# Refined VectorE and TensorE timing in the build-time instruction scheduler, with retuned priorities, slot caps and job order

A Trainium2 kernel in Tile, reviewed for correctness before it was run.

## The reference

~~~python
import jax, jax.numpy as jnp
from jax import lax
import numpy as np
D_MODEL = 1024
BATCH = 1
SEQ = 512
DEPTH = 1
CHUNK = 64
Q_BLOCK = 128
EPS = 1e-6
MLA_HEADS = 8
MLA_NOPE = 64
MLA_ROPE = 32
MLA_V = 64
MLA_Q_RANK = 384
MLA_KV_RANK = 256
ROPE_BASE = 10000.0
MLA_WIDTH = MLA_HEADS * MLA_V
DSA_HEADS = 8
DSA_HEAD_DIM = 64
DSA_WIDTH = DSA_HEADS * DSA_HEAD_DIM
IDX_HEADS = 8
IDX_DIM = 32
TOPK_MAX = 256
REL_BUCKETS = 32
REL_MAX_DIST = 128
IN_SPLITS = (MLA_Q_RANK, MLA_KV_RANK, MLA_ROPE, MLA_WIDTH,
             DSA_WIDTH, DSA_WIDTH, DSA_WIDTH, DSA_WIDTH,
             IDX_HEADS * IDX_DIM, IDX_DIM, IDX_HEADS,
             D_MODEL, D_MODEL)
IN_TOTAL = sum(IN_SPLITS)
kernel_name = 'hybrid_mla_dsa_gated_parallel'
def rmsnorm(x, g):
    xf = x.astype(jnp.float32)
    y = xf * lax.rsqrt(jnp.mean(xf * xf, axis=-1, keepdims=True) + EPS)
    return (y * g.astype(jnp.float32)).astype(x.dtype)
def rope(x, pos):
    half = x.shape[-1] // 2
    freqs = ROPE_BASE ** (-jnp.arange(half, dtype=jnp.float32) / half)
    ang = pos.astype(jnp.float32)[:, None] * freqs[None, :]
    cos = jnp.cos(ang)[None, :, None, :].astype(x.dtype)
    sin = jnp.sin(ang)[None, :, None, :].astype(x.dtype)
    x1, x2 = x[..., :half], x[..., half:]
    return jnp.concatenate([x1 * cos - x2 * sin, x1 * sin + x2 * cos], axis=-1)
def t5_bucket(rel):
    nb = REL_BUCKETS // 2
    max_exact = nb // 2
    ret = (rel > 0).astype(jnp.int32) * nb
    n = jnp.abs(rel)
    nf = jnp.maximum(n, 1).astype(jnp.float32)
    large = max_exact + (jnp.log(nf / max_exact) / np.log(REL_MAX_DIST / max_exact)
                         * (nb - max_exact)).astype(jnp.int32)
    large = jnp.minimum(large, nb - 1)
    return ret + jnp.where(n < max_exact, n, large)
def to_blocks(a):
    return jnp.moveaxis(a.reshape((a.shape[0], -1, Q_BLOCK) + a.shape[2:]), 1, 0)
def from_blocks(a):
    a = jnp.moveaxis(a, 0, 1)
    return a.reshape((a.shape[0], -1) + a.shape[3:])
def mla_attention(q_nope, q_pe, k_nope, k_pe, v, pos):
    scale = (MLA_NOPE + MLA_ROPE) ** -0.5
    key_chunk = pos // CHUNK
    def block(args):
        qn, qp, qpos = args
        logits = (jnp.einsum('bqhd,bkhd->bhqk', qn, k_nope)
                  + jnp.einsum('bqhr,bkr->bhqk', qp, k_pe))
        logits = logits.astype(jnp.float32) * scale
        mask = key_chunk[None, :] <= (qpos // CHUNK)[:, None]
        logits = jnp.where(mask[None, None], logits, -jnp.inf)
        p = jax.nn.softmax(logits, axis=-1).astype(v.dtype)
        return jnp.einsum('bhqk,bkhd->bqhd', p, v)
    out = lax.map(block, (to_blocks(q_nope), to_blocks(q_pe), pos.reshape(-1, Q_BLOCK)))
    return from_blocks(out)
def dsa_attention(q, k, v, q_idx, k_idx, w_idx, rel_bias, pos, topk):
    scale = DSA_HEAD_DIM ** -0.5
    key_chunk = pos // CHUNK
    gather = jax.vmap(lambda src, ids: src[ids])
    def block(args):
        qb, qi, wi, qpos = args
        qchunk = qpos // CHUNK
        s = jnp.einsum('bqhd,bkd->bqhk', qi, k_idx).astype(jnp.float32) * (IDX_DIM ** -0.5)
        score = jnp.einsum('bqhk,bqh->bqk', jax.nn.relu(s),
                           wi.astype(jnp.float32) * (IDX_HEADS ** -0.5))
        admissible = key_chunk[None, :] <= qchunk[:, None]
        score = jnp.where(admissible[None], score, -jnp.inf)
        _, idx = lax.top_k(score, topk)
        valid = (idx // CHUNK) <= qchunk[None, :, None]
        k_sel = gather(k, idx)
        v_sel = gather(v, idx)
        logits = jnp.einsum('bqhd,bqkhd->bhqk', qb, k_sel).astype(jnp.float32) * scale
        bias = rel_bias[t5_bucket(idx - qpos[None, :, None])]
        logits = logits + jnp.transpose(bias, (0, 3, 1, 2)).astype(jnp.float32)
        logits = jnp.where(valid[:, None], logits, -jnp.inf)
        p = jax.nn.softmax(logits, axis=-1).astype(v.dtype)
        return jnp.einsum('bhqk,bqkhd->bqhd', p, v_sel)
    out = lax.map(block, (to_blocks(q), to_blocks(q_idx), to_blocks(w_idx),
                          pos.reshape(-1, Q_BLOCK)))
    return from_blocks(out)
def setup_inputs(seed: int = 0) -> dict:
    key = jax.random.key(seed)
    ks = jax.random.split(key, 13)
    def dense(k, shape):
        return jax.random.normal(k, shape, jnp.float32) * shape[-2] ** -0.5
    def gain(k, shape):
        return 1.0 + 0.05 * jax.random.normal(k, shape, jnp.float32)
    return {
        'x': jax.random.normal(ks[0], (BATCH, SEQ, D_MODEL), jnp.float32),
        'norm_g': gain(ks[1], (DEPTH, D_MODEL)),
        'w_in': dense(ks[2], (DEPTH, D_MODEL, IN_TOTAL)),
        'g_q_lat': gain(ks[3], (DEPTH, MLA_Q_RANK)),
        'w_uq': dense(ks[4], (DEPTH, MLA_Q_RANK, MLA_HEADS * (MLA_NOPE + MLA_ROPE))),
        'g_kv_lat': gain(ks[5], (DEPTH, MLA_KV_RANK)),
        'w_ukv': dense(ks[6], (DEPTH, MLA_KV_RANK, MLA_HEADS * (MLA_NOPE + MLA_V))),
        'w_o_a': dense(ks[7], (DEPTH, MLA_WIDTH, D_MODEL)),
        'w_o_b': dense(ks[8], (DEPTH, DSA_WIDTH, D_MODEL)),
        'w_out': dense(ks[9], (DEPTH, D_MODEL, D_MODEL)),
        'rel_bias': 0.5 * jax.random.normal(ks[10], (REL_BUCKETS, DSA_HEADS), jnp.float32),
        'final_g': gain(ks[11], (D_MODEL,)),
    }
def reference(x, norm_g, w_in, g_q_lat, w_uq, g_kv_lat, w_ukv, w_o_a, w_o_b, w_out,
              rel_bias, final_g):
    B, S, _ = x.shape
    pos = jnp.arange(S, dtype=jnp.int32)
    topk = min(TOPK_MAX, S // 4)
    cuts = np.cumsum(IN_SPLITS)[:-1].tolist()
    for l in range(DEPTH):
        h = rmsnorm(x, norm_g[l])
        (q_lat, c_kv, k_rope, z_a, q_b, k_b, v_b, z_b,
         q_idx, k_idx, w_idx, gate_a, gate_b) = jnp.split(h @ w_in[l], cuts, axis=-1)
        q = (rmsnorm(q_lat, g_q_lat[l]) @ w_uq[l]).reshape(B, S, MLA_HEADS, MLA_NOPE + MLA_ROPE)
        q_nope, q_pe = q[..., :MLA_NOPE], rope(q[..., MLA_NOPE:], pos)
        kv = (rmsnorm(c_kv, g_kv_lat[l]) @ w_ukv[l]).reshape(B, S, MLA_HEADS, MLA_NOPE + MLA_V)
        k_nope, v_a = kv[..., :MLA_NOPE], kv[..., MLA_NOPE:]
        k_pe = rope(k_rope[:, :, None, :], pos)[:, :, 0, :]
        y_a = mla_attention(q_nope, q_pe, k_nope, k_pe, v_a, pos).reshape(B, S, MLA_WIDTH)
        y_a = y_a * jax.nn.silu(z_a)
        y_b = dsa_attention(q_b.reshape(B, S, DSA_HEADS, DSA_HEAD_DIM),
                            k_b.reshape(B, S, DSA_HEADS, DSA_HEAD_DIM),
                            v_b.reshape(B, S, DSA_HEADS, DSA_HEAD_DIM),
                            q_idx.reshape(B, S, IDX_HEADS, IDX_DIM), k_idx, w_idx,
                            rel_bias, pos, topk).reshape(B, S, DSA_WIDTH)
        y_b = y_b * jax.nn.silu(z_b)
        merged = (jax.nn.sigmoid(gate_a) * (y_a @ w_o_a[l])
                  + jax.nn.sigmoid(gate_b) * (y_b @ w_o_b[l]))
        x = x + merged @ w_out[l]
    return rmsnorm(x, final_g)
_drawn_inputs = setup_inputs
def setup_inputs(seed=0):
    import zlib
    import numpy as np
    out = dict(_drawn_inputs(seed))
    spreads = {}
    factors = {'norm_g': 4.559, 'g_q_lat': 8.0, 'g_kv_lat': 8.0, 'rel_bias': 3.131}
    for name, (base, spread) in spreads.items():
        noise = np.random.default_rng([zlib.crc32(name.encode()), seed]).standard_normal(out[name].shape)
        drawn = base * np.exp(spread * noise) if base else spread * noise
        out[name] = __import__('jax').numpy.asarray(drawn.astype(out[name].dtype))
    for name, factor in factors.items():
        out[name] = (out[name] * factor).astype(out[name].dtype)
    return out
~~~

## The kernel before

This version passed the check below.

Parts that the change does not touch are left out, as marked.

~~~python
import math
import random
from contextlib import ExitStack
import numpy as np
import concourse.bass as bass
import concourse.tile as tile
from concourse import mybir
from concourse._compat import with_exitstack
F32 = mybir.dt.float32
I32 = mybir.dt.int32
F32R = mybir.dt.float32r
BF16 = mybir.dt.bfloat16
AF = mybir.ActivationFunctionType
ALU = mybir.AluOpType
AX = mybir.AxisListType
ET = mybir.EngineType
P = 128
S = 512
D = 1024
NK = D // P
NT = S // P
QR, KVR, RD, NOPE, VD, HD = 384, 256, 32, 64, 64, 64
NH = 8
MW = NH * VD
CHUNK = 64
TOPK = 128
EPS = 1e-6
OFF_Q, OFF_KV, OFF_KR, OFF_ZA, OFF_QB, OFF_KB, OFF_VB, OFF_ZB = 0, 384, 640, 672, 1184, 1696, 2208, 2720
OFF_QI, OFF_KI, OFF_WI, OFF_GA, OFF_GB = 3232, 3488, 3520, 3528, 4552
NREL = 640
MASK = -1e30
FILL = -3.0e38
MARK = -3.4e38
BIG = 2.0 ** 127
LOW = -(2.0 ** 126)
NSLOT = 78
NRAW = 4
class Buf:
    def __init__(self, tile, name):
        self.tile, self.name, self.w, self.r, self.written = tile, name, 0.0, 0.0, False
        self.by, self.reads, self.bank, self.kept, self.marks = None, {}, False, None, None
    def __getitem__(self, idx):
        return View(self, self.tile[idx])
    @property
    def all(self):
        return View(self, self.tile)
class Part(Buf):
    def __init__(self, whole, name):
        super().__init__(whole.tile, name)
        self.whole = whole
class Split:
    def __init__(self, whole, at):
        self.whole, self.at = whole, at
        self.low, self.high = Part(whole, whole.name + "l"), Part(whole, whole.name + "h")
    def __getitem__(self, idx):
        return (self.low if idx[1].start < self.at else self.high)[idx]
class View:
    def __init__(self, buf, ap):
        self.buf, self.ap = buf, ap
    def __getitem__(self, idx):
        return View(self.buf, self.ap[idx])
    @property
    def f(self):
        return View(self.buf, self.ap.bitcast(F32))
    def re(self, pattern, **kw):
        return View(self.buf, self.ap.rearrange(pattern, **kw))
    @property
    def n(self):
        n = 1
        for s in self.ap.shape[1:]:
            n *= s
        return n
class Step:
    abias = 0.0
    late = 0.0
    moves = 0.0
    pair = False
    pbias = None
    rush = 0.0
    def __init__(self, options, outs, ins):
        self.options, self.outs, self.ins = options, outs, ins
class Get:
    def __init__(self, pool, cls=None, cap=None):
        self.pool, self.cls, self.cap = pool, cls, cap
class Until:
    def __init__(self, cond):
        self.cond = cond
class Pool_:
    def __init__(self, bufs, fresh=None):
        self.free = list(bufs)
        self.used = {}
        self.fresh = fresh
    def give(self, req):
        if len(self.free) <= SPARE.get(req.cls, 0) or (req.cap is not None and self.used.get(req.cls, 0) >= req.cap):
            return None
        self.free.sort(key=lambda b: (getattr(b, "kept", None) != (req.cls if req.cls in ("lg", "pt") else None), max(b.w, b.r)))
        self.used[req.cls] = self.used.get(req.cls, 0) + 1
        b = self.free.pop(0)
        b.cls = req.cls
        b.home = self
        if self.fresh:
            b.tile, b.written = self.fresh(b, req.cls), False
        return b
def put(*bufs):
    for b in bufs:
        b.home.used[b.cls] -= 1
        b.home.free.append(b)
class Thread:
    def __init__(self, gen, prio):
        self.gen, self.prio, self.req, self.alive, self.off = gen, prio, None, True, 0.0
class Flow:
    @staticmethod
    def lat(src, dst):
        if src == dst or src == "SP" or src is None:
            return 0.0
        if dst == "PE":
            return TO_PE
        return {"PE": 0.2, "ACT": 0.14, "DVE": 0.12 if dst == "ACT" else 0.16, "POOL": 0.08}[src]
    def __init__(self, order):
        self.free = {"PE": 0.6, "ACT": 0.73, "DVE": 0.93, "POOL": 0.73, "SP": 0.73}
        self.hw, self.dma = 0.73, 0.0
        self.pbias = PEARLY
        self.port, self.holder, self.paired, self.pair = 0.0, None, 0.0, None
        self.order = order
        self.threads = []
    def spawn(self, gen, prio):
        t = Thread(gen, prio)
        self.threads.append(t)
        self.advance(t, None)
        return t
    def advance(self, t, value):
        t.off = JITTER * DRAWN.random()
        try:
            t.req = t.gen.send(value)
        except StopIteration:
            t.alive = False
            self.threads.remove(t)
    def start(self, step, eng):
        s = 0.0
        for b in step.ins:
            if not b.written and b not in step.outs:
                return math.inf
            s = max(s, b.w + (RAW_LAG.get(eng, 0.0) if b.by == eng else self.lat(b.by, eng)))
            if b.bank and eng != "PE":
                for e, r in b.reads.items():
                    if e != eng:
                        s = max(s, r + self.lat(e, eng))
        for b in step.outs:
            if not eng == b.by == "SP":
                s = max(s, b.w + self.lat(b.by, eng))
            for e, r in b.reads.items():
                s = max(s, r + self.lat(e, eng))
        self.due = max(self.free[eng], s + SETTLE.get(eng, 0.0))
        s = max(s, self.free[eng])
        if self.shares(step, eng):
            s = max(s, self.port)
            if FENCE and eng == "POOL":
                if s < self.paired + FENCE:
                    s = max(s, self.paired + 0.17)
        return s
    @staticmethod
    def shares(step, eng):
        return step.pair if eng == "DVE" else eng == "POOL" and bool(step.ins) and not step.moves
    def run(self, stop=None):
        while self.threads:
            if stop and stop():
                return
            moved = False
            for t in sorted(self.threads, key=lambda t: t.prio):
                if isinstance(t.req, Get):
                    b = t.req.pool.give(t.req)
                    if b is not None:
                        self.advance(t, b)
                        moved = True
                elif isinstance(t.req, Until) and t.req.cond():
                    self.advance(t, None)
                    moved = True
            if moved:
                continue
            best = None
            for t in self.threads:
                if isinstance(t.req, Step):
                    for i, (eng, dur, emit) in enumerate(t.req.options):
                        s = self.start(t.req, eng)
                        change = SWITCH * (self.shares(t.req, eng) and eng != self.holder and s < self.port + 0.01)
                        key = (max(s, self.due) + change + BIAS * t.prio + t.off + YIELD * self.shares(t.req, eng) * (eng == "POOL") - t.req.rush, t.prio)
                        if len(t.req.options) > 1:
                            fin = s + dur + {"POOL": self.pbias if t.req.pbias is None else t.req.pbias, "ACT": t.req.abias}.get(eng, 0.0)
                            cand = (fin, s, eng, dur, emit, key)
                        else:
                            cand = (0.0, s, eng, dur, emit, key)
                        if i == 0 or cand[0] < mine[0]:
                            mine = cand
                    if best is None or mine[5] < best[1][5]:
                        best = (t, mine)
            if best is None or best[1][1] == math.inf:
                raise RuntimeError("stuck: " + "; ".join(f"{t.gen.__name__}@{t.gen.gi_frame.f_lineno} {type(t.req).__name__} {getattr(t.req, 'cls', '')}" for t in self.threads))
            t, (_, s, eng, dur, emit, _) = best
            step = t.req
            step.made = emit()
            step.fenced = s < self.paired + FENCE
            if eng == "SP":
                self.free["SP"] = s + 0.05
                kind = 0 if step.ins and step.outs else 1 if step.outs else 2
                if s > 25.0:
                    at = max(self.hw, s)
                    self.hw = at + 0.59
                    self.dma = max(self.dma, at + 1.0) + dur * SLOWER[kind]
                    end = self.dma + LAND[kind] + step.late
                else:
                    self.hw = max(self.hw, s) + (0.475 if kind else 0.65)
                    self.dma = max(self.dma, self.hw + 0.65) + dur
                    end = self.dma + (1.5 if s < 0.77 or dur < 0.05 else 2.15 if s < 10.0 else 1.8 if s < 20.0 else 1.0) + step.late
            else:
                self.free[eng] = end = s + dur
                if self.shares(step, eng):
                    self.port, self.holder = end, eng
                    if eng == "DVE":
                        self.paired, self.pair = end, step.made
                    elif step.fenced and self.pair:
                        self.order(step.made, self.pair)
                if step.moves:
                    self.dma = max(self.dma, end + (1.0 if eng == "POOL" else 0.8)) + step.moves
                    end = self.dma + (1.5 if s < 0.77 or step.moves < 0.05 else 2.0 if s < 3.0 else 1.0) + step.late
            for b in step.ins:
                b.r = b.reads[eng] = max(b.r, end)
                if isinstance(b, Part):
                    b.whole.r = b.whole.reads[eng] = max(b.whole.r, end)
            for b in step.outs:
                b.w = max(b.w, end)
                b.written, b.by = True, eng
                if isinstance(b, Part):
                    b.whole.w, b.whole.written, b.whole.by = max(b.whole.w, end), True, eng
            self.advance(t, None)
RAW_LAG = {"DVE": 0.125, "POOL": 0.1, "ACT": 0.1}
PEARLY = -0.5
BIAS = 0.01
SETTLE = {}
YIELD = 0.15
SWITCH = 0.1
JITTER = 0
SEED = 1
DRAWN = random.Random(SEED)
TC_ARGS = {}
@with_exitstack
def tile_block(ctx: ExitStack, tc: tile.TileContext, a: dict, out: bass.AP, bias_dram: bass.AP):
    nc = tc.nc
    const = ctx.enter_context(tc.tile_pool(name="const", bufs=1))
    psum = ctx.enter_context(tc.tile_pool(name="psum", bufs=1, space=bass.MemoryType.PSUM))
    def behind(later, earlier):
        tc.add_manual_dep(later.ins, earlier.ins.name, mybir.DependencyInfo(
            mybir.DependencyClass.Sync, mybir.DependencyReason.DATA), reason="port")
    flow = Flow(behind)
    run, spawn = flow.run, flow.spawn
    ctx.enter_context(tc.manual_schedule(engines={ET.PE, ET.DVE, ET.Activation, ET.Pool, ET.SP}))
    def fixed(name, shape, dt=F32):
        return Buf(const.tile(shape, dt, name=name), name)
    slots = ctx.enter_context(tc.tile_pool(name="slots", bufs=1, reuse_waits="tile"))
    rounded = {"w", "wo", "xg", "h", "qs", "th", "lat", "op", "qpe", "ph", "last", "vv", "ys", "mg", "oh", "hs"}
    uid = [0]
    def fresh(b, cls):
        uid[0] += 1
        return slots.tile([P, S], F32R if cls in rounded else F32, tag=b.name, name=f"{b.name}_{cls}{uid[0]}", bufs=1)
    SB = Pool_([Buf(None, f"s{i}") for i in range(NSLOT + 8 - 2 * NRAW)], fresh)
    RAW = Pool_([fixed(f"raw{i}", [P, 1024]) for i in range(NRAW)])
    VV = Pool_([fixed(f"vv{i}", [P, 4, NT, P], F32R) for i in range(2)])
    QHI = Pool_([fixed(f"qhi{i}", [P, S], F32R) for i in range(4)])
    SMALL = Pool_([fixed(f"sm{i}", [P, 8]) for i in range(16)])
    PS = Pool_([Buf(psum.tile([P, 512], F32, name=f"ps{i}"), f"ps{i}") for i in range(8)])
    ps_bufs = set(id(b) for b in PS.free)
    for i, b in enumerate(PS.free):
        b.bank, b.kept, b.marks = True, (None, "pt", "lg")[max(i // 2 - 1, 0)], np.zeros((4, 512), bool)
    def spot(v):
        ap, whole = v.ap, v.buf.tile
        row = whole.ap[0][0]
        first, col = divmod(ap.offset - whole.offset, row)
        cols = np.array([col])
        for step, n in ap.ap[1:]:
            cols = (cols[:, None] + step * np.arange(n)[None, :]).ravel()
        return slice(first // 32, (first + ap.ap[0][1] + 31) // 32), cols
    def marked(v):
        rows, cols = spot(v)
        return v.buf.marks[rows, cols].all()
    def product_to(v, start):
        rows, cols = spot(v)
        if start:
            v.buf.marks[rows] = False
        v.buf.marks[rows, cols] = True
    def in_ps(v):
        return id(v.buf) in ps_bufs
    def slot(cls, cap=None):
        return Get(SB, cls, cap)
    def bank(cls):
        return Get(PS, cls, {"mm": 3, "lg": 2, "pt": 2, "pv": 1, "e": 6}.get(cls))
    def sc(x):
        return x.ap if isinstance(x, View) else x
    def bufs(*vs):
        return [v.buf for v in vs if isinstance(v, View)]
    def few(x):
        return 0.12 if x.ap.shape[0] < P else 0
    def act_opt(dst, src, func=AF.Copy, scale=None, bias=None, accum=None):
        t = (0.05 if in_ps(src) else 0.1) + 0.00083 * src.n + ((0.18 if in_ps(src) else 0.09) if accum is not None else 0) + (0.09 if isinstance(scale, View) else 0)
        t += (0.1 if isinstance(bias, View) and not in_ps(src) else 0) + few(src) + (0.075 if func == AF.Square else 0)
        def emit():
            if func == AF.Copy and scale is None:
                nc.scalar.copy(dst.ap, src.ap)
            else:
                kw = {}
                if scale is not None:
                    kw["scale"] = sc(scale)
                if bias is not None:
                    kw["bias"] = sc(bias)
                if accum is not None:
                    kw["accum_out"] = sc(accum)
                nc.scalar.activation(dst.ap, src.ap, func, **kw)
        return ("ACT", t, emit)
    def act(dst, src, func=AF.Copy, scale=None, bias=None, accum=None):
        step = Step([act_opt(dst, src, func, scale, bias, accum)], bufs(dst, accum), bufs(src, scale, bias))
        step.count = 2 if accum is not None else 1
        return step
    def rounded_by_dve(dst, src):
        step = Step([("DVE", 0.1 + 0.00052 * src.n, lambda: nc.vector.tensor_copy(dst.ap, src.ap))], bufs(dst), bufs(src))
        step.pair = True
        return step
    def soon(step):
        step.pbias = 0.0
        return step
    def late(step, product):
        step.pbias = 0.0 if product in EARLY else LATE
        return step
    def tt(dst, x, y, op, engs=("DVE",)):
        opts = []
        for e in engs:
            if e == "DVE":
                opts.append(("DVE", 0.07 + 0.00104 * x.n + few(x), lambda: nc.vector.tensor_tensor(dst.ap, x.ap, y.ap, op=op)))
            else:
                opts.append(("POOL", 0.15 + 0.0021 * x.n, lambda: nc.gpsimd.tensor_tensor(dst.ap, x.ap, y.ap, op=op)))
        step = Step(opts, bufs(dst), bufs(x, y))
        step.pair = not (in_ps(x) or in_ps(y))
        return step
    BOTH = ("DVE", "POOL")
    BOTH_SCALE = ("DVE", "ACT")
    def stt(dst, x, s, y, op0, op1):
        step = Step([("DVE", (0.13 if isinstance(s, View) else 0.07) + 0.00104 * x.n,
                      lambda: nc.vector.scalar_tensor_tensor(dst.ap, x.ap, sc(s), y.ap, op0=op0, op1=op1))],
                    bufs(dst), bufs(x, s, y))
        step.pair = not (in_ps(x) or in_ps(y))
        return step
    def ts(dst, x, s1, s2, op0, op1=None):
        t = 0.1 + (0.00104 if in_ps(x) else 0.00052) * x.n + few(x) + 0.03 * isinstance(s1, View)
        kw = {} if op1 is None else {"op1": op1}
        step = Step([("DVE", t, lambda: nc.vector.tensor_scalar(dst.ap, x.ap, sc(s1), s2, op0, **kw))],
                    bufs(dst), bufs(x, s1))
        step.pair = not in_ps(x) and x.n > 8
        return step
    def scale_by(dst, x, s, engs=BOTH):
        opts = []
        for e in engs:
            if e == "DVE":
                t = 0.13 + (0.00104 if in_ps(x) else 0.00052) * x.n
                opts.append((e, t, lambda: nc.vector.tensor_scalar(dst.ap, x.ap, s.ap, None, ALU.mult)))
            elif e == "POOL":
                opts.append((e, 0.25 + 0.00083 * x.n,
                             lambda: nc.gpsimd.tensor_scalar(dst.ap, x.ap, s.ap, 1.0, ALU.mult, ALU.mult)))
            else:
                opts.append(act_opt(dst, x, AF.Copy, s))
        step = Step(opts, bufs(dst), bufs(x, s))
        step.pair = not in_ps(x)
        return step
    def small_pow(dst, src, mul):
        yield Step([("ACT", 0.1, lambda: nc.scalar.activation(dst.ap, src.ap, AF.Copy, scale=mul, bias=EPS)),
                    ("DVE", 0.1, lambda: nc.vector.tensor_scalar(dst.ap, src.ap, mul, EPS, ALU.mult, ALU.add))],
                   bufs(dst), bufs(src))
        yield power(dst)
    def power(dst):
        w = dst.n
        step = Step([("POOL", 0.3 + 0.17 * w,
                      lambda: nc.gpsimd.tensor_tensor(dst.ap, dst.ap, neghalf.tile[:, :w], op=ALU.pow))],
                    bufs(dst), bufs(dst))
        step.rush = RUSH
        return step
    def lo_part(lo, x, hi, engs=BOTH):
        return tt(lo, x, hi.f, ALU.subtract, ("DVE",) if in_ps(x) else engs)
    def split_scaled(hi, lo, x, c):
        yield act(hi, x, AF.Copy, scale=c)
        yield stt(lo, x, c, hi.f, ALU.mult, ALU.subtract)
    def pe(time, outs, ins, emit, count=1):
        step = Step([("PE", time, emit)], bufs(*outs), bufs(*ins))
        step.count = count
        return step
    def stream(n):
        return max(0.0148 + n / 2400, 0.109) - 0.0015 * (n == 256)
    def mm(ps, pairs, start, stop, more=False):
        def emit():
# ... lines 395 to 397 left out
        n = pairs[0][1].n
        t = sum(0.0148 + n / 2400 if n == P and a[0] is b[0] else stream(n) for a, b in zip(pairs, pairs[1:] + [(None, None)]))
        return pe(t, [ps], [v for p in pairs for v in p], emit, len(pairs))
    def mm3(ps, w, x, start, stop, more=False):
        return mm(ps, [(w[0], x[0]), (w[0], x[1]), (w[1], x[0])], start, stop, more)
    def cut(pair, sl):
        return pair[0][:, sl], pair[1][:, sl]
    def turn(parts):
        def emit():
            for d, s in parts:
                product_to(d, True)
                nc.tensor.transpose(d.ap, s.ap, ident.tile)
        return pe(0.109 * len(parts), [d for d, _ in parts], [s for _, s in parts] + [ident.all], emit, len(parts))
    def dma(dst, src):
        d, s = (v.ap if isinstance(v, View) else v for v in (dst, src))
        n = 4
        for x in (dst.ap if isinstance(dst, View) else src.ap).shape:
            n *= x
        return Step([("SP", n / 360000.0, lambda: nc.sync.dma_start(d, s))], bufs(dst), bufs(src))
    def pool_dma(dst, src):
        s = src.ap if isinstance(src, View) else src
        step = Step([("POOL", 0.53, lambda: nc.gpsimd.dma_start(dst.ap, s))], bufs(dst), bufs(src))
        step.late = 0.0 if isinstance(src, View) else 2.5
        step.moves = 4.0 * dst.n * dst.ap.shape[0] / 360000
        yield step
    def pool_add(dst, src):
        step = Step([("POOL", 0.88, lambda: nc.gpsimd.dma_start(dst.ap, sc(src), accum_op=ALU.add))], bufs(dst), bufs(src, dst))
        step.late = ADDED
        step.moves = 8.0 * dst.n * dst.ap.shape[0] / 360000
# ... lines 427 to 430 left out
    def act_dma(dst, src):
        step = Step([("ACT", 0.06, lambda: nc.scalar.dma_start(dst.ap, src))], bufs(dst), [])
        step.moves = 4.0 * dst.n * dst.ap.shape[0] / 360000
        return step
    def act_dma_out(dst, src):
        step = Step([("ACT", 0.06, lambda: nc.scalar.dma_start(dst, src.ap))], [], bufs(src))
        step.moves = 4.0 * src.n * src.ap.shape[0] / 360000
        return step
    def backward(v):
        a = v.ap
        (row, col) = a.ap
        return View(v.buf, bass.AP(a.tensor, a.offset + (col[1] - 1) * col[0], [row, [-col[0], col[1]]]))
    def pool_dma_out(dst, src):
        step = Step([("POOL", 0.53, lambda: nc.gpsimd.dma_start(dst, src.ap))], [], bufs(src))
        step.moves = 4.0 * src.n * src.ap.shape[0] / 360000
        yield step
    def memset(eng, v, value):
        n = {"DVE": 0.01, "POOL": 0.03}[eng] + 0.0005 * v.n
        e = nc.vector if eng == "DVE" else nc.gpsimd
        return Step([(eng, n, lambda: e.memset(v.ap, value))], bufs(v), [])
    ident = fixed("ident", [P, P])
    normg = fixed("normg", [P, NK])
# ... lines 453 to 463 left out
    TOK = [slice(t * P, (t + 1) * P) for t in range(NT)]
    LO, HI = slice(0, 256), slice(256, 512)
    SCORED = slice(P, S)
    SWAP = [(k + 16) % 32 for k in range(32)]
# ... lines 468 to 484 left out
    def zeros(ps, t):
        z = zero.tile.bitcast(BF16)
        def emit():
            product_to(ps.all, True)
            nc.tensor.matmul(ps.tile.rearrange("p (a b) -> p a b", b=P), z,
                             z.rearrange("p (a b) -> p a b", a=1).to_broadcast([P, NT, P]), start=True, stop=True)
        return pe(t, [ps.all], [zero.all], emit)
    def setup_pool():
        yield memset("POOL", mask[0].all, 0.0)
# ... lines 494 to 507 left out
        yield act(kpe[0].all[64:68, :], raw.all[64:68, :])
        for q in list(QHI.free):
            yield from pool_dma(q.all.f[96:100, :], rounded_.all.f[0:4, :])
        put(raw, rounded_)
        done.add("rope")
    FIRST = -1
# ... lines 514 to 557 left out
    def x_squares():
        tiles = []
        def squares():
# ... lines 561 to 570 left out
            ps = yield bank("pv")
            yield turn([(ps[:, TOK[t]], View(rstd, rstd.tile[:, t : t + 1].to_broadcast([P, P]))) for t in range(NT)])
            r = yield slot("rbc")
            yield act(r.all.f, ps.all)
# ... lines 575 to 588 left out
    def split_w(raw, w, dst, key, cls="w", cap=None, release=False, early=False, added=False, high=None):
        hi = yield slot(cls, cap)
        lo = yield slot(cls, cap)
        yield rounded_by_dve(hi[:, :w], raw) if key == FIRST and early else act(hi[:, :w], raw)
        if high is not None:
            high[key] = hi
        def low():
            step = lo_part(lo[:, :w], raw, hi[:, :w])
            yield soon(step) if early else step
            if release:
                put(raw.buf)
            dst[key] = (hi, lo)
        if early:
# ... lines 602 to 632 left out
    def early_mm():
# ... lines 634 to 638 left out
        for k in range(NK):
# ... lines 640 to 642 left out
            if k == 0:
                for cw, cx in ((0, 0), (1, 0), (0, 1)):
                    for m in range(2):
                        yield mm(qi_ps[m][:, SCORED], [(w[m][cw], xk[cx])], not (cw or cx), False)
            else:
                for m in range(2):
# ... lines 649 to 831 left out
    def bits(v):
        return v.ap.bitcast(I32)
    def tiny(outs, ins, emit):
        step = Step([("DVE", 0.07, emit)], outs, ins)
        step.pair = len(ins) == 2
        return step
    def select_keys():
# ... lines 839 to 842 left out
        B, T, A, M, S, N = (x[:, n3] for x in (bound, trial, after, miss, total, need))
# ... lines 844 to 961 left out
    def multiplier():
        for job in jobs:
            if job.body:
                yield from job.body(job)
    def whole(pair):
        return pair[0].all, pair[1].all
    def proj(name, c, take, prio):
# ... lines 969 to 1324 left out
    SC_A = (NOPE + RD) ** -0.5
# ... lines 1326 to 1432 left out
    KEYS = Pool_([])
# ... lines 1434 to 1458 left out
    LAST = Pool_([])
    LOCK = Pool_([Buf(None, "lock")])
# ... lines 1461 to 1809 left out
    def out_job(product, c):
        h, g = {1: (0, 0), 2: (0, 1), 3: (1, 1), 4: (0, 1), 6: (0, 0)}.get(product, (0, 0))
        def prep(job):
            raw = [job.raw[:, 512 * i : 512 * i + 512] for i in range(2)]
# ... lines 1814 to 1854 left out
    def finish(t, half, c0, c1, ps, nth, how, keep=False):
        pieces = t == 1 and half == 1
        last = pieces and c0 > 0
        if pieces and not isinstance(xr[t, half], Split):
            xr[t, half] = Split(xr[t, half], 256)
        r = xr[t, half][:, c0:c1].f
        if (t, half) not in rg:
            rg[t, half] = None
            y = yield slot("rg")
            rg[t, half] = Split(y, 256) if pieces else y
        yield Until(lambda: rg[t, half] is not None)
        y = rg[t, half][:, c0:c1].f
        if how == "bank":
# ... lines 1868 to 1872 left out
        if not keep and how != "bank":
            put(ps)
        done.add(("read", t, nth))
        if last:
            yield Until(lambda: t in begun)
            rs = begun[t]
            step = Step([("DVE", 0.16 + 0.00104 * r.n, lambda: nc.vector.tensor_tensor_reduce(
                y.ap, r.ap, r.ap, op0=ALU.mult, op1=ALU.add, scale=1.0, scalar=rs.tile[:, 1:2],
                accum_out=rs.tile[:, 0:1]))], bufs(y) + [rs], bufs(r) + [rs])
            step.count = 2
            step.pair = True
# ... lines 1884 to 1887 left out
        spawn(square(t, r, nth), -5 if t == 1 else -1)
        yield soon(tt(y, r, fg[half].all.f[:, c0:c1], ALU.mult, ("DVE",) if pieces or how == "bank" else BOTH))
        if how == "bank":
            yield is_done(("sq", t, nth))
# ... lines 1892 to 1897 left out
    def scale_out(t, count):
# ... lines 1899 to 1910 left out
        if t == 1:
# ... lines 1912 to 1915 left out
            yield scale_by(x, x, rs[:, 0:1], ("DVE",))
            yield act_dma_out(out[TOK[t], 512:1024], rg[t, 1].whole.all.f)
            return
        for half in range(2):
# ... lines 1920 to 1926 left out
    def product(n, banks, left, cols, more=False, each=lambda i: ()):
        if n in TILEWISE:
            for i in range(2):
                for k in range(4):
                    yield Until(lambda: k in left and (n, k) in right)
                    x = cut(left[k], slice(cols + i * P, cols + i * P + P))
                    yield mm3(banks[i].all, x, whole(right[n, k]), k == 0 and not more, k == 3, more)
                    if i:
                        put(*right[n, k])
                yield from each(i)
            return
        for k in range(4):
            yield Until(lambda: k in left and (n, k) in right)
            for i in range(2):
                x = cut(left[k], slice(cols + i * P, cols + i * P + P))
                yield mm3(banks[i].all, x, whole(right[n, k]), k == 0 and not more, k == 3, more)
            put(*right[n, k])
    def z_parts(z, i):
        return [(z[1], 0, 256), (z[2], 256, 512)] if i else [(z[0], 0, 512)]
    def output():
# ... lines 1947 to 2027 left out
        for i in range(2):
            for ps, c0, c1 in z_parts(z, i):
                yield is_done(("read", 2 + i, 1 + (c0 > 0)), ("sum", i, 1))
                for k in range(4):
                    yield Until(lambda: k in left4 and (3, k) in right)
                    yield mm3(ps[:, c0:c1], tuple(q[:, i * P : i * P + P] for q in left4[k]), cut(right[3, k], slice(c0, c1)), False, k == 3, True)
                spawn(finish(i, 1, c0, c1, ps, 1 + (c0 > 0), "once"), -5 if i else 0)
            spawn(scale_out(i, 2 + i), -5 if i else 5)
    outs = [(p, c) for p, n in ((1, 2), (7, 4), (2, 2), (6, 2), (5, 4), (4, 2), (3, 2)) for c in range(n)]
    for item in QUEUE.split():
        kind, n = item[:2].lower(), item[2:]
        how = proj if item[0].islower() else lambda *tile: in_pairs(tile)
        if kind == "ga" or kind == "gb":
            gate("w_" + kind, int(n), how)
        elif kind == "za" or kind == "zb":
            silu2("w_" + kind, int(n), how)
        elif kind == "pe":
            qpe_job()
        elif kind == "ma":
            mla_job(int(n))
        elif item == "VB":
            values2()
        elif kind in ("va", "vb"):
            values(kind[1], int(n))
        elif kind == "sb":
            dsa_jobs(int(n), how)
        elif kind == "ou":
            out_job(*outs.pop(0))
    for m in range(2 * NK):
        branch_out("ab"[m // NK], m % NK)
        for _ in range(OUT_AT.count(m)):
            out_job(*outs.pop(0))
    for o in outs:
        out_job(*o)
    spawn(setup(), 0)
# ... lines 2063 to 2070 left out
    for i in range(1, NT):
        spawn(scores(i), PSCORE)
    spawn(bias_table(), 5)
    if KEPT:
# ... lines 2075 to 2083 left out
        spawn(lane("b", dsa_head, b), PHEAD + 1)
    for h in range(NH):
        spawn(dsa_base(h), 11 + 0.1 * h)
    for br in "ab":
        for j in range(4):
            spawn(y_gate(br, j), 8)
    spawn(input_sums(), PSUMS)
    if XOUT:
        spawn(fetch_held(), PSUMS - 1)
    spawn(fetch_gates(), 9)
    spawn(final_loads(), 20)
    spawn(output(), 15)
    run()
PSQ = 1.0
PSET = 2.0
NORM = ('DVE', 'POOL', 'ACT')
NORM_ABIAS = 0.0
NORM_B = ('DVE', 'ACT')
NORM_BIAS = 0
NWARM = 10
XAT = 3
QPOOL = 1
PHCAP = 7
WCAP = 10
TCAP = 5
PTOPK = 17.0
PSCORE = 8.0
PFILL = 12.0
PHEAD = 8.0
OUT_AT = (0, 1, 2, 4, 6, 8, 10)
ORDER = [0,1,2,3]
QUEUE = 'ga0 ga1 pe ma0 ga2 za0 va1 va0 ma1 ga3 za1 ma2 ga4 ga5 ma3 za2 za3 sb0 VB GA6 GA7 SB1 GB0 GB1 SB2 ZB0 ZB1 GB2 GB3 SB3 GB4 GB5 ZB2 ZB3 gb6 ou ou gb7 ou'
LATE = 0.75
EARLY = (1, 7, 2)
ADDED = 1.5
ADDW = ()
ADDP = ()
ADDV = ()
RUSH = 0.2
YBOTH = ((), (0, 1, 2))
BADD = 0
AHEAD = 0
FENCE = 3.0
APART = 2
YSA = 4
YSB = 5
TILEWISE = (4,)
START = 0
SEARCH = ()
BEHIND = (0, 0)
TURNED = ()
LASTS = {0: (("ACT",), ("ACT",)), 2: (("ACT", "DVE"), ("ACT",)), 3: (("ACT", "DVE"), ("ACT",))}
KEPT = 0
LAND = 1.5, 1.3, 1.4
SLOWER = 1.8, 1.13, 1.09
TO_PE = 0.19
KMOVED = 1
APIECE = 0
PSEARCH = 10.0
PLOW = 9.0
PREST = 11.0
SPARE = {'w': 3, 'wo': 6, 'sig': 3}
XOUT = 0
PSUMS = 5.0
PCAP = 12
BIAS_AT = ('a', 1)
NHELD = 3
ROCAP = 3
SUMS_AT = ('a', 4)
AWAY = (0, 1, 2, 3, 4, 5, 6, 7)
def _shape_constants():
    half = RD // 2
    freqs = (np.float32(10000.0) ** (-np.arange(half, dtype=np.float32) / np.float32(half))).astype(np.float32)
    ang = np.arange(S, dtype=np.float32)[:, None] * freqs[None, :]
    cos, sin = np.cos(ang).T.astype(np.float32), np.sin(ang).T.astype(np.float32)
    ropec = np.tile(np.concatenate([cos, cos], 0), (4, 1))
    ropes = np.tile(np.concatenate([-sin, sin], 0), (4, 1))
    rel = np.arange(-511, NREL - 511)
    n = np.abs(rel)
    nf = np.maximum(n, 1).astype(np.float32)
    large = 8 + (np.log(nf / np.float32(8)) / np.float32(np.log(16)) * np.float32(8)).astype(np.int32)
    bucket = (rel > 0) * 16 + np.where(n < 8, n, np.minimum(large, 15))
    onehot = (np.arange(32)[:, None] == bucket[None, :]).astype(np.float32)
    tile_of, half = np.arange(S) // P, np.arange(S) % P // CHUNK
    rows = np.arange(NT)[:, None] == tile_of[None, :]
    chunk = np.stack([rows * (half == 0), rows * (half == 1) * np.float32(MASK)]).astype(np.float32)
    return {"ident": np.eye(P, dtype=np.float32), "ropec": ropec, "ropes": ropes,
            "onehot": np.concatenate([onehot, onehot]), "chunk": chunk}
def _pack(w, kper):
    k, c = w.shape
    return np.ascontiguousarray(w.reshape(k // (P * kper), kper, P, c).transpose(0, 2, 1, 3).reshape(-1, P, kper * c))
def _tiles(w):
    return np.concatenate([_pack(w[:, c : c + P], w.shape[0] // P) for c in range(0, w.shape[1], P)], 0)
def _layout(x, norm_g, w_in, g_q_lat, w_uq, g_kv_lat, w_ukv, w_o_a, w_o_b, w_out, rel_bias, final_g):
    x, w, uq, ukv = x[0], w_in[0], w_uq[0], w_ukv[0]
    oa, ob, wo = w_o_a[0], w_o_b[0], w_out[0]
    d = {}
    d["x"] = np.ascontiguousarray(x)
# ... lines 2182 to 2202 left out
    d["w_o"] = np.concatenate([_tiles(oa), _tiles(ob)], 2)
    d["w_out"] = np.concatenate([_pack(wo[:, :512], 2), _pack(wo[:, 512:], 2)], 0)
    d["rel_bias"] = np.concatenate([rel_bias, rel_bias], 0)
    d["final_g"] = np.ascontiguousarray(final_g)
    d.update(_shape_constants())
    return {k: np.ascontiguousarray(v) for k, v in d.items()}
def kernel(**inputs):
    import concourse.bacc as _bacc
    from concourse.bass_utils import run_bass_kernel_spmd as _run
    arrays = _layout(**{k: np.asarray(v) for k, v in inputs.items()})
    nc = _bacc.Bacc("TRN2", target_bir_lowering=False, num_devices=1)
    aps = {k: nc.dram_tensor(k, v.shape, F32, kind="ExternalInput").ap() for k, v in arrays.items()}
    out = nc.dram_tensor("out", (S, D), F32, kind="ExternalOutput").ap()
    bias_dram = nc.dram_tensor("bias_scratch", (NH, P, NREL), F32, kind="Internal").ap()
# ... lines 2217 to 2221 left out
~~~

## The change

The kernel is emitted by a host-side list scheduler that predicts when each engine could start each step and emits the steps in that order. This change makes the prediction closer to the chip. VectorE pays a delay when an operand starts in a different 32-partition quadrant from the last one used in that memory, or when it overwrites what it has just read, and TensorE pays a small stall when it waits on another engine. The priorities, slot caps, job queue and output-weight positions are then retuned for the new model so that the emitted order is shorter end to end.

~~~diff
--- before.py
+++ after.py
@@ -64,8 +64,12 @@
         return View(self.buf, self.ap.bitcast(F32))
     def re(self, pattern, **kw):
         return View(self.buf, self.ap.rearrange(pattern, **kw))
     @property
+    def place(self):
+        whole = self.buf.tile
+        return self.buf.bank, (self.ap.offset - whole.offset) // (whole.ap[0][0] * 32)
+    @property
     def n(self):
         n = 1
         for s in self.ap.shape[1:]:
             n *= s
@@ -76,10 +80,18 @@
     moves = 0.0
     pair = False
     pbias = None
     rush = 0.0
+    at = None
     def __init__(self, options, outs, ins):
         self.options, self.outs, self.ins = options, outs, ins
+    def on(self, out, *ins):
+        self.at = out.place, [v.place for v in ins]
+        return self
+    def places(self):
+        if self.at:
+            return self.at
+        return (self.outs[0].bank, 0) if self.outs else None, [(b.bank, 0) for b in self.ins]
 class Get:
     def __init__(self, pool, cls=None, cap=None):
         self.pool, self.cls, self.cap = pool, cls, cap
 class Until:
@@ -122,8 +134,9 @@
         self.pbias = PEARLY
         self.port, self.holder, self.paired, self.pair = 0.0, None, 0.0, None
         self.order = order
         self.threads = []
+        self.read, self.write = {}, {}
     def spawn(self, gen, prio):
         t = Thread(gen, prio)
         self.threads.append(t)
         self.advance(t, None)
@@ -148,17 +161,33 @@
         for b in step.outs:
             if not eng == b.by == "SP":
                 s = max(s, b.w + self.lat(b.by, eng))
             for e, r in b.reads.items():
-                s = max(s, r + self.lat(e, eng))
+                s = max(s, r + (REREAD.get(eng, 0.0) if e == eng else self.lat(e, eng)))
         self.due = max(self.free[eng], s + SETTLE.get(eng, 0.0))
+        if eng == "PE":
+            others = max([b.w + self.lat(b.by, eng) for b in (*step.ins, *step.outs) if b.by != eng] +
+                         [r + self.lat(e, eng) for b in step.outs for e, r in b.reads.items() if e != eng], default=0.0)
+            s = max(s, self.free[eng]) + min(STALL, max(0.0, others - self.free[eng] + LEAD))
+            return s
         s = max(s, self.free[eng])
+        if eng == "DVE" and self.held(step):
+            s = max(s, self.free[eng] + HELD)
         if self.shares(step, eng):
             s = max(s, self.port)
             if FENCE and eng == "POOL":
                 if s < self.paired + FENCE:
                     s = max(s, self.paired + 0.17)
         return s
+    def held(self, step):
+        out, ins = step.places()
+        return any(self.read.get(m, q) != q for m, q in ins) or out is not None and self.write.get(out[0], out[1]) != out[1]
+    def moved(self, step):
+        out, ins = step.places()
+        for m, q in reversed(ins):
+            self.read[m] = q
+        if out is not None:
+            self.write[out[0]] = out[1]
     @staticmethod
     def shares(step, eng):
         return step.pair if eng == "DVE" else eng == "POOL" and bool(step.ins) and not step.moves
     def run(self, stop=None):
@@ -212,8 +241,10 @@
                     self.dma = max(self.dma, self.hw + 0.65) + dur
                     end = self.dma + (1.5 if s < 0.77 or dur < 0.05 else 2.15 if s < 10.0 else 1.8 if s < 20.0 else 1.0) + step.late
             else:
                 self.free[eng] = end = s + dur
+                if eng == "DVE":
+                    self.moved(step)
                 if self.shares(step, eng):
                     self.port, self.holder = end, eng
                     if eng == "DVE":
                         self.paired, self.pair = end, step.made
@@ -235,12 +266,16 @@
 RAW_LAG = {"DVE": 0.125, "POOL": 0.1, "ACT": 0.1}
 PEARLY = -0.5
 BIAS = 0.01
 SETTLE = {}
-YIELD = 0.15
-SWITCH = 0.1
+REREAD = {"DVE": 0.115}
+HELD = 0.115
+LEAD = 0.1
+STALL = 0.1
+YIELD = 0.05
+SWITCH = 0.2
 JITTER = 0
-SEED = 1
+SEED = 10
 DRAWN = random.Random(SEED)
 TC_ARGS = {}
 @with_exitstack
 def tile_block(ctx: ExitStack, tc: tile.TileContext, a: dict, out: bass.AP, bias_dram: bass.AP):
@@ -331,27 +366,27 @@
     def tt(dst, x, y, op, engs=("DVE",)):
         opts = []
         for e in engs:
             if e == "DVE":
-                opts.append(("DVE", 0.07 + 0.00104 * x.n + few(x), lambda: nc.vector.tensor_tensor(dst.ap, x.ap, y.ap, op=op)))
+                opts.append(("DVE", 0.07 + 0.00104 * x.n, lambda: nc.vector.tensor_tensor(dst.ap, x.ap, y.ap, op=op)))
             else:
                 opts.append(("POOL", 0.15 + 0.0021 * x.n, lambda: nc.gpsimd.tensor_tensor(dst.ap, x.ap, y.ap, op=op)))
-        step = Step(opts, bufs(dst), bufs(x, y))
+        step = Step(opts, bufs(dst), bufs(x, y)).on(dst, x, y)
         step.pair = not (in_ps(x) or in_ps(y))
         return step
     BOTH = ("DVE", "POOL")
     BOTH_SCALE = ("DVE", "ACT")
     def stt(dst, x, s, y, op0, op1):
         step = Step([("DVE", (0.13 if isinstance(s, View) else 0.07) + 0.00104 * x.n,
                       lambda: nc.vector.scalar_tensor_tensor(dst.ap, x.ap, sc(s), y.ap, op0=op0, op1=op1))],
-                    bufs(dst), bufs(x, s, y))
+                    bufs(dst), bufs(x, s, y)).on(dst, x, y)
         step.pair = not (in_ps(x) or in_ps(y))
         return step
     def ts(dst, x, s1, s2, op0, op1=None):
-        t = 0.1 + (0.00104 if in_ps(x) else 0.00052) * x.n + few(x) + 0.03 * isinstance(s1, View)
+        t = 0.1 + (0.00104 if in_ps(x) else 0.00052) * x.n + 0.03 * isinstance(s1, View)
         kw = {} if op1 is None else {"op1": op1}
         step = Step([("DVE", t, lambda: nc.vector.tensor_scalar(dst.ap, x.ap, sc(s1), s2, op0, **kw))],
-                    bufs(dst), bufs(x, s1))
+                    bufs(dst), bufs(x, s1)).on(dst, x)
         step.pair = not in_ps(x) and x.n > 8
         return step
     def scale_by(dst, x, s, engs=BOTH):
         opts = []
@@ -2104,24 +2139,24 @@
 XAT = 3
 QPOOL = 1
 PHCAP = 7
 WCAP = 10
-TCAP = 5
-PTOPK = 17.0
-PSCORE = 8.0
+TCAP = 7
+PTOPK = 15.0
+PSCORE = 3.0
 PFILL = 12.0
 PHEAD = 8.0
-OUT_AT = (0, 1, 2, 4, 6, 8, 10)
+OUT_AT = (2, 3, 5, 9, 10, 11, 13)
 ORDER = [0,1,2,3]
-QUEUE = 'ga0 ga1 pe ma0 ga2 za0 va1 va0 ma1 ga3 za1 ma2 ga4 ga5 ma3 za2 za3 sb0 VB GA6 GA7 SB1 GB0 GB1 SB2 ZB0 ZB1 GB2 GB3 SB3 GB4 GB5 ZB2 ZB3 gb6 ou ou gb7 ou'
+QUEUE = 'ga0 ga1 pe ma0 ga2 za0 va1 va0 ma1 ga3 za1 ma2 ga4 ga5 ma3 za2 za3 sb0 VB SB1 GA6 GA7 GB0 GB1 SB2 ZB0 ZB1 GB2 GB3 SB3 GB4 GB5 ZB2 ZB3 gb6 ou ou gb7 ou'
 LATE = 0.75
 EARLY = (1, 7, 2)
 ADDED = 1.5
 ADDW = ()
 ADDP = ()
 ADDV = ()
 RUSH = 0.2
-YBOTH = ((), (0, 1, 2))
+YBOTH = ((0, 1), (0, 1, 2))
 BADD = 0
 AHEAD = 0
 FENCE = 3.0
 APART = 2
@@ -2135,21 +2170,21 @@
 LASTS = {0: (("ACT",), ("ACT",)), 2: (("ACT", "DVE"), ("ACT",)), 3: (("ACT", "DVE"), ("ACT",))}
 KEPT = 0
 LAND = 1.5, 1.3, 1.4
 SLOWER = 1.8, 1.13, 1.09
-TO_PE = 0.19
+TO_PE = 0.23
 KMOVED = 1
 APIECE = 0
 PSEARCH = 10.0
 PLOW = 9.0
 PREST = 11.0
-SPARE = {'w': 3, 'wo': 6, 'sig': 3}
+SPARE = {'w': 3, 'wo': 8, 'sig': 3}
 XOUT = 0
 PSUMS = 5.0
-PCAP = 12
+PCAP = 11
 BIAS_AT = ('a', 1)
 NHELD = 3
-ROCAP = 3
+ROCAP = 2
 SUMS_AT = ('a', 4)
 AWAY = (0, 1, 2, 3, 4, 5, 6, 7)
 def _shape_constants():
     half = RD // 2
~~~

## The check

The check is the build for the chip, then a run in the instruction-level simulator with its race detector on. The run must end, and the outputs must be finite and agree with the reference within bounds. The ways it can end:

A. it passes
B. a data race: two accesses to the same memory (SBUF, PSUM or DRAM) that nothing orders, a PSUM bank conflict among them
C. a semaphore race: a wait that different increments can meet, or an increment or clear that is not ordered with a wait and can change what the wait sees
D. deadlock or hang: instructions wait on each other for ever, whether the build finds the cycle, the simulator stops, or the run times out
E. NaN or inf turns up in an output or on the way
F. wrong values: finite, but they differ from the reference by more than the check allows
G. a read of memory that was never written or still holds another tile's data, or an access out of bounds
H. the build refuses the kernel: no space, an operand or instruction that the hardware rules do not allow, or a check of the builder such as low-precision accumulation
I. the chip stops the program with an error

## The review, before the run

**What the change can reach.** `Flow.start` and `Flow.run` choose the emission order and the engine among a step's options. No `emit` body changes in the diff. The semaphores are Tile's, derived from the emitted instructions, so a wrong estimate costs time and not ordering. The exposures are new Python that throws, a host order that gets stuck, an engine choice that is not legal, and a latent order assumption that the old order satisfied.

**New Python.**
- `place` computes `(self.ap.offset - whole.offset) // (whole.ap[0][0] * 32)`. `spot` already reads the same `offset` and `ap[0][0]` on PSUM tiles, and `backward` reads `a.offset` and `a.ap` on views. `Part` passes `whole.tile` to `Buf`, so split tiles have a base too.
- `.f` is a same-size bitcast, so offsets keep their unit.
- `.on` is called only in `tt`, `stt` and `ts`, whose dst and tensor operands are Views. Other VectorE steps fall back to `(b.bank, 0)`, and every `Buf` has `bank`.
- `self.moved(step)` does not collide with the local `moved` in `run`.
- The PE branch uses `default=0.0`. `lat` handles `None` and `"SP"`. Unwritten inputs still return `math.inf` before that branch.
- `held` and `moved` follow the rule on the Trainium skill's VectorE page: the first input sets the read quadrant, the output sets the write quadrant, per memory. `reversed(ins)` leaves the first input last, as intended. A mistake here would only affect time.

**Manual dependencies.** `self.order(step.made, self.pair)` ties a GpSimd step to a VectorE step already emitted. The edge points backward in emission order, so it cannot form a cycle with other edges that point backward. `tt` and `scale_by` return their instruction from the lambda, and a missing `pair` is tested.

**PSUM.** Bank caps are unchanged: mm 3, lg 2, pt 2, pv 1, e 6, over eight banks. The order of matmuls within a group is fixed by its generator. `product_to` tracks written bits per quadrant and column, and clears them on `start`, at emission. That matches the PSUM page's account of `first_mm`, which clears the whole bank in the quadrants written. Reordering between banks does not alter a group.

**Engine choice.** `YBOTH` now offers GpSimd for what appears to be branch a, j 0 and 1. The PSUM page says GpSimd cannot reach PSUM, so a PSUM operand would be refused. Branch b already used `(0, 1, 2)`. With pv capped at one bank, the inputs of the steps offered to GpSimd should be SBUF slots. The code that reads `YBOTH` is not shown, so this is inference.

**Slots and job counts.**
- `outs` holds 2+4+2+2+4+2+2 = 18 jobs. The queue pops 3, `OUT_AT` pops 7, and the tail loop takes 8. The new `OUT_AT` also has seven entries, all below 16.
- The queue holds the same items; only `SB1` moves ahead of `GA6 GA7`, so that pair stays adjacent.
- The pool has 78+8-8 = 78 slots. `TCAP` gains two and `PCAP` loses one.
- `SPARE['wo']` rises from 6 to 8, so `wo` is granted only with nine or more free slots, which leaves more for earlier consumers. It can be met late, once earlier consumers have returned theirs.
- `ROCAP` falls from 3 to 2, so the loads that it caps can hold fewer slots.
- SBUF sizes shown do not change.

**Slot reuse.** Each slot tag has `bufs=1`. A slot returns through `put` in generator code, normally after its last step is emitted. A `put` that relied on another thread having already read could surface as wrong values or a slot deadlock. The shown `put` calls follow their readers, or sit behind `Until` and `is_done`.

**Numerics.** Products, splits and accumulation order are unchanged. Moving an fp32 multiply from VectorE to GpSimd should not matter.

**Least trusted place.** The joint effect of `TCAP`, `PCAP`, `SPARE` and `ROCAP` on hold-and-wait among threads whose bodies are left out. A cycle there would raise "stuck" or a slot deadlock at build.

Chances: A 0.83, B 0.02, C 0.01, D 0.06, E 0.01, F 0.03, G 0.02, H 0.02, I 0.00.

Forecast: A.

## The result

The version passed the check. It also gave the right result on a Trainium2 chip.

## Which parts matter

Each of these was run through the same check:

- the change without its part at lines 335 to 346 (from `opts.append(("DVE", 0.07 + 0.00104 * x.n + few(x), lambda: nc.vector.t`) of the kernel before: passed the check
- the change without its part at lines 350 to 2115 (from `t = 0.1 + (0.00104 if in_ps(x) else 0.00052) * x.n + few(x) + 0.03 * i`) of the kernel before: passed the check

## Why

The change alters when and on which engine the host model thinks a step would start. In `Flow.run` the estimate picks a thread and one of its options. The step is then made by `step.made = emit()`, and no `emit` body differs in the diff. Synchronisation on the chip comes from the emitted instructions and their operands, with the port edges of `self.order` added. A wrong `HELD`, `STALL` or `REREAD` can therefore shift the order, the engine or slot chosen and which port edges are added, but the ordering that the operands require is still derived from them.

**Publication after emission.** The generator resumes at `self.advance(t, None)`, after `emit()`. In `split_w` the line `yield soon(step) if early else step` precedes `put(raw.buf)` and `dst[key] = (hi, lo)`. In `product`, each `put(*right[n, k])` follows the `mm3` steps that read the pair. A `put` moved above its `yield` could give the slot to another thread while a read was still to be emitted, whatever the timing numbers.

**Unwritten inputs.** The new PE branch returns early, but the loop with `if not b.written and b not in step.outs:` and `return math.inf` stands above it. Had the branch come first, a matmul could have been chosen before its operand was written. On reuse, of the pools whose construction is shown, this guard is sharp only for `SB`, whose slots have `written` cleared by `b.tile, b.written = self.fresh(b, req.cls), False`. `PS` and `RAW` have no `fresh`, so their flag stays set on reuse. There, generator order and the `Until` conditions carry the order.

**New Python.** `on` ends in `return self`. Without that, `step.pair = ...` would fail on `None`. `default=0.0` covers a PE step with no foreign operand. `place` divides by 32 partition rows, which is nonzero for these tiles, and `spot` already used the same fields.

**Added edges.** `self.order(step.made, self.pair)` ties a GpSimd step to a VectorE step emitted earlier, so this edge cannot point forward.

**Counts.** `outs` holds 2+4+2+2+4+2+2 = 18 jobs. The queue pops 3, `OUT_AT` pops 7 and the last loop takes 8. `QUEUE` keeps the same items and moves only `SB1`. A lost projection item could have left its consumers waiting and raised "stuck"; a lost `ou` would only have left its job to the last loop.

**The runs.** Without lines 335 to 346, `tt` and `stt` go back to the default places and `tt` regains `few(x)`; it passed. Without lines 350 to 2115, `ts` goes back, and so do `TCAP`, `PTOPK`, `PSCORE`, `OUT_AT` and `QUEUE`; it passed too. That second run kept `SPARE` at 8, `PCAP` at 11 and `ROCAP` at 2 beside the old `TCAP` of 5, so these caps finished without the larger `TCAP`, at least with the old queue and priorities. With the version before and the full change, four settings of the scheduler pass, which fits the view that it decides time and not results.

**Not settled.** Undoing `YBOTH`, `SPARE`, `PCAP`, `ROCAP`, `TO_PE` or the new branches in `Flow` one by one was not run. The code that reads `YBOTH` is left out, so that the inputs of the steps it offers GpSimd lie in SBUF is not shown; the pass fits it, but nothing shows that GpSimd was picked for the steps that `YBOTH` newly offers it. How far the emitted orders differ from each other is not shown, and neither is any time gained.

## On a chip

The Trainium skill's page "VectorE: DVE Perf Modes" describes a hang that depends on which VectorE instructions follow one whose two SBUF inputs start in different quadrants, so a new order could matter there. Tile makes the later VectorE instructions that can hang with such an instruction wait for it; nothing shown says whether this changes under `tc.manual_schedule`, or whether the simulator models the hang. The run on a Trainium2 chip gave the right result, so this order did not hang in that run. Nothing shown tells whether the new delay estimates match the chip or make the kernel faster.

## The review in hindsight

The forecast was right. The deciding step was "No `emit` body changes in the diff", together with the account of what the scheduler may alter: emission order and engine choice. From there the review closed the Python errors, the job count of 18 and the direction of the manual edges, each against a line.

Its least trusted place, the joint effect of `TCAP`, `PCAP`, `SPARE` and `ROCAP`, was a fair one. The run without lines 350 to 2115 undid `TCAP` alone of the four and still passed, which weakens that suspicion without testing each cap.

Two points were left out, though neither hid a fault. The review did not note that `written` is cleared only for pools with `fresh`, so the `math.inf` guard does not protect a reused bank or raw buffer. It also did not mention the order-dependent quadrant hang, which Tile guards against with waits.

## What to carry to other kernels

When a change touches only a build-time scheduler, first check whether any emitted instruction changes, then check that buffers are published and released only after the step that uses them is emitted. Next check each new early return against the guards above it, and recount job lists and caps. Undoing parts of a retuning and running the check again, as was done here, can show where correctness leans on particular numbers, for the settings tried. A new VectorE order also deserves a look at two-input instructions whose SBUF operands start in different quadrants.
